# A change to a kernel

A Trainium2 kernel in raw Bass. Each change is traced through the code before it is run; then its result is given, and at the end why.

## The inputs

From the reference program:

~~~python
D_MODEL = 1024
BATCH = 1
SEQ = 1024
DEPTH = 1
D_MIX = D_MODEL
HEAD_DIM = 64
N_Q_HEADS = 8
N_KV_HEADS = 2
Q_PER_KV = N_Q_HEADS // N_KV_HEADS
D_ATTN = N_Q_HEADS * HEAD_DIM
D_CONV = D_MIX - D_ATTN
CONV_WIDTH = 31
WINDOW = 128
BLOCK = 128
N_BUCKETS = 32
MAX_EXACT = N_BUCKETS // 2
MAX_DISTANCE = 128
D_FF = int(math.ceil(8 * D_MODEL / 3 / 256) * 256)
EPS = 1e-6
D_Q = N_Q_HEADS * HEAD_DIM
D_KV = N_KV_HEADS * HEAD_DIM
D_IN = D_Q + 2 * D_KV + 2 * D_CONV
CHUNK = 64
Q_BLOCK = 128
MEM_LEN = 256
MLA_HEADS = 4
MLA_Q_RANK = 256
MLA_KV_RANK = 128
MLA_NOPE = 64
MLA_ROPE = 32
MLA_V = 128
ROPE_THETA = 10000.0
FOX_HEADS = 4
FOX_DIM = 64
CHK_HEADS = 4
CHK_DIM = 64
CHK_LEFT = 8
BAND = (CHK_LEFT + 1) * CHUNK
REL_MAX = 128
REL_SIZE = (CHUNK - 1) + REL_MAX + 1
A_WIDTH = MLA_HEADS * MLA_V
B_WIDTH = FOX_HEADS * FOX_DIM
C_WIDTH = CHK_HEADS * CHK_DIM
MIX_WIDTH = A_WIDTH + B_WIDTH + C_WIDTH
IN_WIDTH = sum(IN_SIZES)
CROSS_HEADS = 4
CROSS_DIM = 128
def setup_inputs(seed=0):
    out = dict(first_inputs(seed))
    for name, value in second_inputs(seed + 1).items():
        if name != "x":
            out[name + "_2"] = value
    return out
def setup_inputs(seed=0):
    import zlib
    import numpy as np
    out = dict(_drawn_inputs(seed))
    spreads = {}
    factors = {'attn_sinks': 8.0,
     'q_norm_2': 6.653,
     'norm_cross_2': 8.0,
     'norm_mem_2': 8.0,
     'norm_ffn_2': 2.757}
    for name, (base, spread) in spreads.items():
        noise = np.random.default_rng([zlib.crc32(name.encode()), seed]).standard_normal(out[name].shape)
        drawn = base * np.exp(spread * noise) if base else spread * noise
        out[name] = jnp.asarray(drawn.astype(out[name].dtype))
    for name, factor in factors.items():
        out[name] = (out[name] * factor).astype(out[name].dtype)
    return out
~~~

## The kernel

This version passes the check below. Parts that the changes do not touch are left out, as marked.

~~~python
import math
from contextlib import ExitStack
import numpy as np
import concourse.bass as bass
from concourse import mybir
F32 = mybir.dt.float32
F32R = mybir.dt.float32r
ACT = mybir.ActivationFunctionType
ALU = mybir.AluOpType
AX = mybir.AxisListType
S = 1024
D = 1024
NT = 8
FF = 2816
NF = FF // 128
EPS = 1e-6
NEG = -1e30
TAPS = 31
KB = 1024
class Queue:
    def __init__(self, sem):
        self.sem, self.items, self.count, self.met = sem, [], 0, {}
    def put(self, fn, *waits, inc=True):
        need = {}
        for sem, value in flat(waits):
            if self.met.get(sem.name, 0) < value:
                self.met[sem.name] = value
                need[sem.name] = (sem, value)
        if inc:
            self.count += 1
        self.items.append((list(need.values()), fn, inc))
        return (self.sem, self.count) if inc else None
    def last(self):
        return [(self.sem, self.count)] if self.count else []
    def run(self, eng):
        for need, fn, inc in self.items:
# ... lines 37 to 41 left out
class Landing:
    def __init__(self, sem):
        self.sem, self.count = sem, 0
    def start(self, queue, out, in_, *waits, **how):
        self.count += 16
        sem = self.sem
        queue.put(lambda e: e.dma_start(out, in_, **how).then_inc(sem, 16), *waits, inc=False)
        return (sem, self.count)
    def last(self):
        return [(self.sem, self.count)] if self.count else []
class Place:
    def __init__(self, ap, index=0):
        self.ap, self.index, self.free = ap, index, []
# ... lines 55 to 57 left out
    def take(self):
        self.n += 1
        return self.places[(self.n - 1) % len(self.places)]
# ... lines 61 to 74 left out
    oh1 = np.zeros((33, 383), np.float32)
# ... lines 76 to 90 left out
    ropeq = np.concatenate([cos.T, cos.T, -sin.T, sin.T], 0)
# ... lines 92 to 98 left out
def build(nc, ctx, I, out_dram):
    BASE = 16512
    RING = 5
# ... lines 102 to 108 left out
    def sb(name, shape, at, dt=F32):
        return nc.alloc_sbuf_tensor_at(name, shape, dt, offset=at)
    def big(name, shape, kb, dt=F32):
        return sb(name, shape, BIG + int(kb * KB), dt)
    def sem(name):
        return ctx.enter_context(nc.semaphore(name))
    PE, AC, DV, PL, SP = (Queue(sem("s_" + n)) for n in ("pe", "act", "dve", "pool", "sp"))
    def mark():
        return PE.last() + AC.last() + DV.last() + PL.last()
    P = ctx.enter_context(nc.psum_tensor("P", [128, 8, 512], F32))
    PF = P[:, :, :].rearrange("p b n -> p (b n)")
    banks = [Place(P[:, i, :], i) for i in range(8)]
    bank_turn = [0]
    def take_bank():
        b = banks[bank_turn[0] % 8]
        bank_turn[0] += 1
        return b
    stage = [sb(f"stage{i}", [128, 1024], off["stage"] + 4 * KB * i) for i in range(2)]
    WH = [sb(f"wh{i}", [128, 1024], off["wh"] + 4 * KB * i, F32R) for i in range(RING)]
    WL = [sb(f"wl{i}", [128, 1024], off["wl"] + 4 * KB * i, F32R) for i in range(RING)]
    AH = sb("ah", [128, 8, 1024], off["ah"], F32R)
    AL = sb("al", [128, 8, 1024], off["al"], F32R)
# ... lines 131 to 137 left out
    sinks = small("sinks", 8)
# ... lines 139 to 143 left out
    def col(n=1):
        if stat_at[0] + n > 480:
            stat_at[0] = 0
        stat_at[0] += n
        return stats[:, stat_at[0] - n:stat_at[0]]
    l_const = Landing(sem("l_const"))
    l_stage = [Landing(sem(f"l_stage{i}")) for i in range(2)]
    l_xr = [Landing(sem(f"l_xr{i}")) for i in range(2)]
    l_gb = [Landing(sem(f"l_gb{i}")) for i in range(2)]
    l_h = [Landing(sem(f"l_h{i}")) for i in range(2)]
# ... lines 154 to 160 stand in the diff
    h2 = nc.dram_tensor("h2", (S, D), F32, kind="Internal").ap()
    h3 = nc.dram_tensor("h3", (S, D), F32, kind="Internal").ap()
    h4 = nc.dram_tensor("h4", (S, D), F32, kind="Internal").ap()
    sk1 = nc.dram_tensor("sk1", (8, 128 * 384), F32, kind="Internal")
    sk2 = nc.dram_tensor("sk2", (4, 128 * 768), F32, kind="Internal")
    t_ident = l_const.start(SP, ident[:, :], I["c_ident"])
    t_nhalf = DV.put(lambda e: e.memset(nhalf[:, :], -0.5))
    def mm(out, l, r, start, stop, *waits, inc=False):
        return PE.put(lambda e: e.matmul(out, l, r, start=start, stop=stop), *waits, inc=inc)
    def mm3(out, lh, ll, rh, rl, start, stop, *waits, inc=False):
        mm(out, lh, rh, start, False, *waits)
        mm(out, lh, rl, False, False)
        return mm(out, ll, rh, False, stop, inc=inc)
    def tr(out, in_, *waits, inc=False):
        p = in_.shape[0]
        return PE.put(lambda e: e.transpose(out, in_, ident[0:p, 0:p]), t_ident, *waits, inc=inc)
    def act(out, in_, func, *waits, **kw):
        return AC.put(lambda e: e.activation(out, in_, func, **kw), *waits)
    def tt(out, a, b, op, *waits):
        return DV.put(lambda e: e.tensor_tensor(out, a, b, op), *waits)
    def ts(out, a, s1, s2, op0, op1, *waits):
        if op1 is None:
            return DV.put(lambda e: e.tensor_scalar(out, a, s1, None, op0), *waits)
        return DV.put(lambda e: e.tensor_scalar(out, a, s1, s2, op0, op1), *waits)
    def stt(out, a, s, b, op0, op1, *waits):
        return DV.put(lambda e: e.scalar_tensor_tensor(out, a, s, b, op0, op1), *waits)
    def cp(out, in_, *waits):
        return DV.put(lambda e: e.tensor_copy(out, in_), *waits)
    def inv_sqrt(v, *waits):
        r = col(v.shape[1])
        n = v.shape[1]
        return r, PL.put(lambda e: e.tensor_tensor(r, v, nhalf[:, 0:n], ALU.pow), t_nhalf, *waits)
    plan = []
    sent = [0]
    used = [0]
# ... lines 196 to 214 stand in the diff
        c = used[0]
        used[0] += 1
        while sent[0] <= c:
            send_chunk()
        k = Chunk()
        k.slot = w_slots[c % RING]
        k.hi, k.lo, k.ready = WH[c % RING], WL[c % RING], ready.pop(c)
        return k
# ... lines 223 to 225 left out
    def chunk_done(k, token):
        k.slot.free = [token]
        if sent[0] < len(plan) and sent[0] < used[0] + RING - 1:
            send_chunk()
    def cols_chunk(w, c0, nk=8, n=128):
        src = w[:, c0:c0 + n].rearrange("(k p) c -> p k c", p=128)
# ... lines 232 to 234 left out
        parts = []
# ... lines 236 to 273 left out
        src = w_uq[k * 128:(k + 1) * 128, :].rearrange("p (h c) -> p h c", h=4)
        for a, b, at in ((0, 96, 0), (80, 96, 96), (64, 80, 112)):
# ... lines 276 to 288 left out
    col_ready = [[] for _ in range(NT)]
    col_free = [[] for _ in range(NT)]
    def turn_in(src, n, t, k0, *waits):
        made, last = [], None
        for g in range(0, n, 4):
            w = min(4, n - g)
            b = take_bank()
            for j in range(w):
                last = tr(b.ap[:, 128 * j:128 * j + 128], src[:, 128 * (g + j):128 * (g + j) + 128],
                          b.free, *waits, inc=(j == w - 1))
            made += split_in(b, w, AH[:, k0 + g:k0 + g + w, 128 * t:128 * t + 128],
                             AL[:, k0 + g:k0 + g + w, 128 * t:128 * t + 128], last, col_free[t])
        col_ready[t] = col_ready[t] + made
        return last
    def split_in(b, w, hi, lo, *waits):
        v = b.ap[:, 0:128 * w].rearrange("p (k c) -> p k c", k=w)
        t_hi = act(hi, v, ACT.Copy, *waits)
        t_lo = tt(lo, v, hi.bitcast(F32), ALU.subtract, t_hi, *waits)
        b.free = [t_lo]
        return [t_hi, t_lo]
    pending = []
    def flush():
        while pending:
            pending.pop(0)()
    def feature_unit(k, lhs, nk, rhs, th, b, *waits):
        for i in range(nk):
            lh, ll = lhs(i)
            rh, rl = rhs(i)
            tok = mm3(b.ap, lh, ll, rh, rl, i == 0, i == nk - 1, k.ready, b.free, *waits, inc=(i == nk - 1))
# ... lines 318 to 362 stand in the diff
            self.after = list(after)
            self.t_gb = [None, None]
# ... lines 365 to 377 left out
        def keep(self, t, b, tok, *waits):
            t_m = cp(M0[t][:, :], b.ap, tok, self.after, *waits)
# ... lines 380 to 398 left out
        def b(self, t, b, tok):
            H, X = HT[t % 2], XR[t % 2]
            h = H.ap
            if self.g_post is not None:
# ... lines 403 to 406 left out
                t_h = tt(h[:, :], h[:, :], X.ap[:, :], ALU.add, t_u, self.t_x[t])
            else:
                tt(h[:, 0:512], M0[t][:, :], X.ap[:, 0:512], ALU.add, self.m0[t], self.t_x[t], H.free)
                t_h = tt(h[:, 512:], b.ap, X.ap[:, 512:], ALU.add, tok)
                b.free = [t_h]
# ... lines 412 to 418 stand in the diff
            t_v = ts(v, s, 1.0 / D, EPS, ALU.mult, ALU.add, t_s)
            self.r2[t] = inv_sqrt(v, t_v)
# ... lines 421 to 435 stand in the diff
            ks = order[j]
            tail = 2 if j == 0 else min(8, len(ks))
            held = []
# ... lines 439 to 460 left out
            for t in range(NT):
# ... lines 462 to 467 left out
                if j == 0:
                    passage.keep(t, banks[t], tok, *keep_waits)
                    if t == NT - 1:
                        for k in chunks:
                            chunk_done(k, tok)
                        if extra:
# ... lines 474 to 499 stand in the diff
        return rs, act(dst, src, ACT.Exp, t_nm, *waits, bias=nm, accum_out=rs)
    SGT = [sb(f"sg{i}", [128, 512], off["sg"] + 2 * KB * i) for i in range(2)]
    SGR = Ring([Place(t) for t in SGT])
    oh1 = big("oh1", [33, 383], 20)
    rb1 = big("rb1", [33, 8], 22)
    oh2a = big("oh2a", [128, 767], 24)
    oh2b = big("oh2b", [64, 767], 28)
    rb2a = big("rb2a", [128, 4], 32)
    rb2b = big("rb2b", [64, 4], 32.5)
    ones_row = DV.put(lambda e: e.memset(rb1[32:33, :], 1.0))
    cw = big("cw", [34, 512], 33)
    x0 = [Place(big(f"x0_{i}", [128, 1024], at)) for i, at in enumerate((56, 60, 64, 68, 80, 84))]
    l_x0 = l_xr + l_h + l_out
    n0 = [Place(big(f"n0_{i}", [128, 1024], 4 * i)) for i in range(4)]
    t_x0 = {}
    def load0(t):
# ... lines 516 to 538 stand in the diff
        s, v = col(), col()
        t_s = act(N.ap[:, :], X.ap[:, :], ACT.Square, t_x0[t], N.free, accum_out=s)
        t_v = ts(v, s, 1.0 / D, EPS, ALU.mult, ALU.add, t_s)
        stat0[t] = inv_sqrt(v, t_v)
    def norm0(t):
        X, N = x0[t % 6], n0[t % 4]
        r, t_r = stat0[t]
        t_n = stt(N.ap[:, :], X.ap[:, :], r, GB[1][:, :], ALU.mult, ALU.mult, t_r, t_g0)
# ... lines 547 to 562 stand in the diff
            square0(t + 2)
    def turn0(t):
        n0[t % 4].free = [turn_in(n0[t % 4].ap, 8, t, 0, t_n0[t])]
# ... lines 566 to 586 stand in the diff
    hp = big("hp", [128, 4, 1054], 36)
    acc = big("acc", [128, 4, 1024], 52.5)
# ... lines 589 to 596 left out
        t_m = tr(b.ap[:, 34 * c:34 * c + 34], cw[0:34, 128 * c:128 * c + 128], t_misc, b.free, inc=(c == 3))
    t_cw = cp(cwt[:, :, :], b.ap[:, 0:136].rearrange("p (c w) -> p c w", c=4), t_m)
    b.free = [t_cw]
    first = []
    t_hp0 = DV.put(lambda e: e.memset(hp[:, :, 0:30], 0.0))
    t_nsink = ts(nsink[:, :], sinks[:, :], -1.0, None, ALU.mult, None, t_misc)
    taps = []
    def tap_steps(c, t_h):
        state = [None]
        def step(w):
            def go():
                src = hp[:, c, w:w + 1024]
                if w == 0:
                    state[0] = ts(acc[:, c, :], src, cwt[:, c, 0:1], cwt[:, c, 31:32], ALU.mult, ALU.add,
                                  t_h, t_cw, t_hp0, first)
# ... lines 612 to 618 stand in the diff
    prod = Ring([Place(big(f"prod{i}", [128, 512], 80.5 + 2 * i)) for i in range(3)])
    ptaps = []
    p_acc = [None, None]
    def pool_taps(t_h):
        def step(w, hf):
            def go():
                src, dst = hp[:, 0, w + 512 * hf:w + 512 * hf + 512], acc[:, 0, 512 * hf:512 * hf + 512]
                if w == 0:
                    p_acc[hf] = act(dst, src, ACT.Identity, t_h, t_cw, t_hp0, first, scale=cwt[:, 0, 0:1],
                                    bias=cwt[:, 0, 31:32])
                    return
                g = prod.take()
                t_p = act(g.ap[:, :], src, ACT.Copy, g.free, first, scale=cwt[:, 0, w:w + 1])
                p_acc[hf] = PL.put(lambda e: e.tensor_tensor(dst, dst, g.ap[:, :], ALU.add), t_p, p_acc[hf])
                g.free = [p_acc[hf]]
            return go
        ptaps.extend(step(w, hf) for w in range(TAPS) for hf in range(2))
    def spare():
        some_taps(4)
        for _ in range(min(3, len(ptaps))):
            ptaps.pop(0)()
    for c in range(4):
# ... lines 641 to 646 left out
        def glu(th, b, tok):
            g, t_g = sg[th]
            t = tt(hp[:, c, 30 + 512 * th:542 + 512 * th], b.ap, g.ap[:, :], ALU.mult, tok, t_g)
# ... lines 650 to 656 stand in the diff
            first += mark() + l_xr[0].last() + l_xr[1].last() + l_sk[0].last() + l_sk[1].last()
            t_b1 = l_bias.start(SP, b1[:, :, :], bass.AP(sk1, 127, [[383, 128], [128 * 384, 8], [1, 256]]), first)
            pool_taps(t_hc)
        else:
            tap_steps(c, t_hc)
    t_kz = []
# ... lines 663 to 667 left out
    def k_out(th, b, tok):
        cs = slice(512 * th, 512 * th + 512)
        t = []
        for g in range(2):
            for s_ in range(2):
                o, i = kp1[64 * s_:64 * s_ + 64, 2 * g + s_, cs], b.ap[64 * g:64 * g + 64, :]
# ... lines 674 to 686 stand in the diff
            b = take_bank()
            for j in range(4):
                t = 4 * g + j
                t_m = tr(b.ap[:, 128 * j:128 * j + 128], v1t[:, 128 * t:128 * t + 128], t_vt, b.free, inc=(j == 3))
            t_c = act(v1[:, 4 * g:4 * g + 4, :], b.ap.rearrange("p (t d) -> p t d", t=4), ACT.Copy, t_m, first)
# ... lines 692 to 695 left out
    def q_out(m):
        def go(th, b, tok):
            t = act(q1[:, m, 512 * th:512 * th + 512], b.ap, ACT.Copy, tok, first, scale=0.125)
            t_q1[m] = t
# ... lines 700 to 709 stand in the diff
    def attention(steps, scores, soft, turn, values):
        n = len(steps)
# ... lines 712 to 728 left out
    later = []
# ... lines 730 to 736 left out
    st = {}
    steps1 = [(n, g) for n in range(NT) for g in range(4)]
    def sc1(i):
        n, g = steps1[i]
        W = 128 if n == 0 else 256
# ... lines 742 to 747 left out
        st[i] = {"W": W, "sc": t_m}
# ... lines 749 to 761 left out
        b.free = [t_x]
        t_n = stt(nm, mx, -1.0, nsink[:, 2 * g:2 * g + 2], ALU.mult, ALU.min, t_x, t_nsink)
# ... lines 764 to 778 left out
        s.free = [t_m]
        o, v = pt.ap[:, 0:2 * nb, :], b.ap[:, 0:256 * nb].rearrange("p (k c) -> p k c", c=128)
        t_c = cp(o, v, t_m, pt.free) if i % 3 == 0 else act(o, v, ACT.Copy, t_m, pt.free)
        b.free = [t_c]
        d["pt"] = t_c
    def va1(i):
# ... lines 785 to 794 left out
        pt.free = [t_m]
        if g == 3:
# ... lines 797 to 803 left out
            def turn_y():
                bank_turn[0] = 7
# ... lines 806 to 838 stand in the diff
            for j in range(4):
                t_m = tr(b.ap[:, 128 * j:128 * j + 128], yc1[4 * th + j].ap[:, 128 * c:128 * c + 128], t_y, b.free,
                         inc=(j == 3))
            t_s = act(g.ap[:, :], b.ap, ACT.Silu, t_m, g.free, bias=cwt[:, c, 33:34], scale=cwt[:, c, 32:33])
            b.free = [t_s]
            cs = slice(512 * th, 512 * th + 512)
            t_hi = act(ZH[:, c, cs], g.ap[:, :], ACT.Copy, t_s, done1)
# ... lines 846 to 856 stand in the diff
            v = lambda i: (k.hi[:, 128 * i:128 * i + 128], k.lo[:, 128 * i:128 * i + 128])
            b = take_bank()
            cs = slice(512 * th, 512 * th + 512)
            tok = feature_unit(k, v, 4, lambda i: (ZH[:, i, cs], ZL[:, i, cs]), th, b, [t_z[th, c] for c in range(4)])
            hi, lo = AH[:, 4 + m, cs], AL[:, 4 + m, cs]
            t_hi = act(hi, b.ap, ACT.Copy, tok, col_free[0])
            t_lo = tt(lo, b.ap, hi.bitcast(F32), ALU.subtract, t_hi, col_free[0])
            b.free = [t_lo]
# ... lines 865 to 871 stand in the diff
    eight = [list(range(8))] * 2
    token_stage(eight, lambda j, p: p, lambda j, p, t: col_ready[t], pas)
    ff_big = big("ff", [128, NF, 1024], 0)
    def ffn(x, g_post, g_pre, h, final=False):
        nonlocal pas
        t_ff = {}
        held = {}
        first_in = mark() + l_h[0].last() + l_h[1].last()
        class Split:
# ... lines 881 to 925 stand in the diff
                spent = flatten([split.made[a] for a in range(14, 22)])
                p = self.pas = Passage.__new__(Passage)
# ... lines 928 to 964 left out
            def d(self, t):
                self.p.d(t)
# ... lines 967 to 975 left out
    ckp = big("ckp", [128, 4, 1024], 24)
# ... lines 977 to 980 left out
    yc = big("yc", [128, 8, 256], 62.5)
    gout = sb("gout", [128, 1024], off["sg"])
    fqp = big("fqp", [128, 4, 1024], 70.5)
    fkp = big("fkp", [128, 4, 1024], 16)
    CH = big("ch", [128, 3, 1024], 32, F32R)
    CL = big("cl", [128, 3, 1024], 44, F32R)
# ... lines 987 to 989 left out
    t_cq, t_ck = [], []
    def cq_out(m):
        def go(th, b, tok):
            t_cq.append(act(cq[:, m, 512 * th:512 * th + 512], b.ap, ACT.Copy, tok, in0, scale=0.125))
            return [t_cq[-1]]
        return go
    def pair_out(dst, m, toks, scale, waits):
        def go(th, b, tok):
            t = []
            for s_ in range(2):
                t.append(act(dst[64 * s_:64 * s_ + 64, 2 * m + s_, 512 * th:512 * th + 512],
                             b.ap[64 * s_:64 * s_ + 64, :], ACT.Copy, tok, waits, scale=scale))
# ... lines 1002 to 1014 stand in the diff
            b = take_bank()
            for p in range(8):
                k, ii = ks[p // 2], p % 2
# ... lines 1018 to 1027 stand in the diff
        t_fv[t] = act(fv[:, t, :], b.ap[:, 0:256], ACT.Copy, tok, in1)
        t_cv[t] = act(cv[:, t, :], b.ap[:, 256:512], ACT.Copy, tok, in1)
        return [t_cv[t]]
    token_group(512, fvcv_out)
    def heads_attention(kind, q, k, v, nh, dv, width, p_ring, pt_ring, o_ring, finish, t_q, t_k, t_v, began):
        steps = [(i, h) for i in range(NT) for h in range(nh)]
        st, rows = {}, {}
        pairs = [(0, 1), (2, 3)]
        tb = Ring([banks[4], banks[5]])
        def sc(x):
            i, h = steps[x]
            a, b = width(i)
            W = b - a
# ... lines 1041 to 1113 left out
    def group_norm(o, n, g0, junk, t_o, *waits):
        s, v = col(), col()
        t_s = act(junk, o, ACT.Square, t_o, *waits, accum_out=s)
        t_v = ts(v, s, 1.0 / n, EPS, ALU.mult, ALU.add, t_s)
        r, t_r = inv_sqrt(v, t_v)
        return r, t_r
    in2 = mark()
    t_yc = {}
    def chunk_finish(i, o, t_o, x):
        r, t_r = group_norm(o.ap[:, :], 256, 768, yc[:, i, :], t_o, in2)
        t_yc[i] = stt(yc[:, i, :], o.ap[:, :], r, gout[:, 768:1024], ALU.mult, ALU.mult, t_r, t_gout)
        o.free = [t_yc[i]]
# ... lines 1126 to 1129 left out
    bank_turn[0] = 0
# ... lines 1131 to 1144 left out
    def narrow_out(t, b, tok):
        T = tt_ring[t % 2]
# ... lines 1147 to 1150 left out
        t_s = act(T.ap[:, 0:256], b.ap[:, 0:256], ACT.Square, tok, w, accum_out=sq[:, 0:1])
        t_s2 = act(T.ap[:, 256:384], b.ap[:, 256:384], ACT.Square, tok, w, accum_out=sq[:, 1:2])
        t_a = ts(v[:, 0:1], sq[:, 0:1], 1.0 / 256, EPS, ALU.mult, ALU.add, t_s)
        t_b = ts(v[:, 1:2], sq[:, 1:2], 1.0 / 128, EPS, ALU.mult, ALU.add, t_s2)
        r, t_r = inv_sqrt(v, t_a, t_b)
# ... lines 1156 to 1160 left out
        t1 = tt(T.ap[:, 448:480], ra[:, 0, :], ra[:, 1, :], ALU.add, ta, tb1, tb2, w)
        t2 = stt(T.ap[:, 0:256], b.ap[:, 0:256], r[:, 0:1], gq[:, 0:256], ALU.mult, ALU.mult, t_r, t_rk)
        t3 = stt(T.ap[:, 256:384], b.ap[:, 256:384], r[:, 1:2], gq[:, 256:384], ALU.mult, ALU.mult)
# ... lines 1164 to 1183 left out
    tok = token_group(420, narrow_out)
# ... lines 1185 to 1189 left out
        for dst in (fqp, fkp):
# ... lines 1191 to 1194 left out
    t1 = ts(fl[:, :], fl[:, :], fbias[0:4, 0:1], None, ALU.add, None, in4, t_fb)
    t2 = stt(z1[:, :], fl[:, :], -1.0, fl[:, :], ALU.mult, ALU.max, t1, in4)
    t3 = act(z1[:, :], z1[:, :], ACT.Exp, t2, scale=-1.0)
# ... lines 1198 to 1202 left out
    for h in range(4):
        z = 64 * (1 - h % 2)
# ... lines 1205 to 1218 stand in the diff
    SQ = [Place(big(f"sq3_{i}", [128, 256], 56 + i)) for i in range(2)]
    in5 = mark() + [t_aug]
    for q_ in SQ:
        q_.free = list(in5)
    def fox_finish(i, o, t_o, x):
        sq = SQ[i % 2]
        r, t_r = group_norm(o.ap[:, :], 256, 512, sq.ap[:, 0:256], t_o, sq.free)
        t_y = stt(o.ap[:, :], o.ap[:, :], r, gout[:, 512:768], ALU.mult, ALU.mult, t_r, t_gout)
        sq.free = [t_r]
# ... lines 1228 to 1234 left out
    bank_turn[0] = 0
    for t in range(NT):
        col_free[t] = mark()
    in6 = mark()
    mq = big("mq", [128, 4, 1024], 56)
# ... lines 1240 to 1246 stand in the diff
    t_mz = [DV.put(lambda e: e.memset(mk[96:128, :, :], 0.0), in6), DV.put(lambda e: e.memset(mq[96:128, :, :], 0.0), in6)]
    for h in range(4):
# ... lines 1249 to 1251 left out
    for h in range(4):
        for th in range(2):
            b = take_bank()
            cs = slice(512 * th, 512 * th + 512)
            tok = feature_unit(k, lambda i: (k.hi[:, 512 * i + 128 * h:512 * i + 128 * h + 128],
                                             k.lo[:, 512 * i + 128 * h:512 * i + 128 * h + 128]), 2,
# ... lines 1258 to 1265 stand in the diff
    k = next_chunk()
    for h in range(4):
        for th in range(2):
# ... lines 1269 to 1277 left out
    for t in range(NT):
        b = take_bank()
# ... lines 1280 to 1286 stand in the diff
    in7 = mark()
    p4 = [Place(big(f"p4_{i}", [128, 1024], 24 + 4 * i)) for i in range(3)]
# ... lines 1289 to 1292 left out
        q_.free = list(in7)
    def mla_finish(i, o, t_o, x):
        sq = SQ4[i % 2]
        r, t_r = group_norm(o.ap[:, :], 512, 0, sq.ap[:, :], t_o, sq.free)
        t_y = stt(o.ap[:, :], o.ap[:, :], r, gout[:, 0:512], ALU.mult, ALU.mult, t_r, t_gout)
        sq.free = [t_r]
# ... lines 1299 to 1305 left out
    bank_turn[0] = 0
# ... lines 1307 to 1316 left out
    def xq_out(m):
        def go(th, b, tok):
            t_xq.append(act(xq[:, m, 512 * th:512 * th + 512], b.ap, ACT.Copy, tok, in8, scale=128 ** -0.5))
# ... lines 1320 to 1333 stand in the diff
        t_s = act(memn[i][:, :], memx[i][:, :], ACT.Square, t_g, in9, accum_out=s)
# ... lines 1335 to 1341 stand in the diff
            for j in range(4):
                kk = 4 * g + j
                t_m = tr(b.ap[:, 128 * j:128 * j + 128], memn[i][:, 128 * kk:128 * kk + 128], t_n[i], b.free,
# ... lines 1345 to 1351 stand in the diff
        b = take_bank()
        for i in range(8):
            tok = mm3(b.ap[:, 0:256], k.hi[:, 128 * i:128 * i + 128], k.lo[:, 128 * i:128 * i + 128], MH[:, i, :],
                      ML[:, i, :], i == 0, i == 7, k.ready, b.free, t_mh, inc=(i == 7))
        t0 = act(xk[:, m, :], b.ap[:, 0:256], ACT.Copy, tok, in8)
        b.free = [t0]
# ... lines 1358 to 1369 left out
        t0 = cp(xv[:, t, :], vb[t].ap, tok, in8)
# ... lines 1371 to 1385 left out
    bank_turn[0] = 0
# ... lines 1387 to 1407 left out
        for need, fn, inc in SP.items:
# ... lines 1409 to 1434 left out
~~~

## The check

Each version is built for the chip and then run in the instruction-level simulator with its race detector on. The run must end, and the outputs must be finite and agree with the reference within bounds. A version can fail by a data race, a semaphore race, a deadlock, NaN or inf, wrong values, a read of memory that it has not written, or a refusal by the build. The simulator fills memory that was never written with NaN and refuses most reads of bytes that still belong to an earlier tile. The race detector takes semaphore waits and drains, with what follows from them, as order. Queue order serves between TensorE's matmuls and transposes, except in the row-tile case below; on another engine it does not order a compute instruction's write after an earlier compute instruction's read, whatever the distance. It also counts as data races, when nothing orders them, two engines on one PSUM bank and 32-partition quadrant, reads included; two matmuls from different row tiles of one tiling mode into one bank and quadrant; and two Pool instructions in which different Q7 cores both read or both write the same 16 partitions, the cores being counted from each operand's start partition. A wait on an engine's compute instruction covers its earlier compute instructions. Most reads of SBUF or PSUM bytes last written under another tensor's name are refused, padding included.

## Change 1, to the kernel above

~~~diff
--- before.py
+++ after.py
@@ -154,7 +154,7 @@
     l_bias = Landing(sem("l_bias"))
     l_sk = [Landing(sem(f"l_sk{i}")) for i in range(2)]
     l_aug = Landing(sem("l_aug"))
-    l_out = [Landing(sem(f"l_out{i}")) for i in range(2)]
+    l_out = [Landing(sem(f"l_out{i}")) for i in range(4)]
     l_misc = Landing(sem("l_misc"))
     l_mem = Landing(sem("l_mem"))
     h1 = nc.dram_tensor("h1", (S, D), F32, kind="Internal").ap()
@@ -196,19 +196,25 @@
     w_slots = [Place(None, i) for i in range(RING)]
     s_slots = [Place(stage[i], i) for i in range(2)]
     ready = {}
+    landed = {}
+    def load_chunk():
+        c = len(landed)
+        if c < len(plan):
+            st = s_slots[c % 2]
+            for dst, src in plan[c][1]:
+                landed[c] = l_stage[c % 2].start(SP, dst(st.ap), src, st.free)
     def send_chunk():
         c = sent[0]
         sent[0] += 1
-        n, parts = plan[c]
+        n = plan[c][0]
         st, sl = s_slots[c % 2], w_slots[c % RING]
-        for dst, src in parts:
-            t_in = l_stage[c % 2].start(SP, dst(st.ap), src, st.free)
         i = sl.index
-        t_hi = act(WH[i][:, 0:n], st.ap[:, 0:n], ACT.Copy, t_in, sl.free)
+        t_hi = act(WH[i][:, 0:n], st.ap[:, 0:n], ACT.Copy, landed[c], sl.free)
         t_lo = PL.put(lambda e: e.tensor_tensor(WL[i][:, 0:n], st.ap[:, 0:n], WH[i][:, 0:n].bitcast(F32), ALU.subtract),
-                      t_in, t_hi, sl.free)
+                      landed[c], t_hi, sl.free)
         st.free = [t_hi, t_lo]
         ready[c] = [t_hi, t_lo]
+        load_chunk()
     class Chunk:
         pass
     def next_chunk():
@@ -318,45 +324,31 @@
         return tok
     def act_cols(th, nk=8):
         return lambda i: (AH[:, i, 512 * th:512 * th + 512], AL[:, i, 512 * th:512 * th + 512])
-    def feature_tile(evac, between=None):
-        k = next_chunk()
-        v = lambda i: (k.hi[:, 128 * i:128 * i + 128], k.lo[:, 128 * i:128 * i + 128])
-        for th in range(2):
-            if th == 1:
-                flush()
-            b = take_bank()
-            tok = feature_unit(k, v, 8, act_cols(th), th, b, [col_ready[t] for t in range(4 * th, 4 * th + 4)])
-            if th == 1:
-                chunk_done(k, tok)
-            b.free = flatten(evac(th, b, tok))
-            if between:
-                between()
-        return tok
     def flatten(tokens):
         return list(flat([tokens]))
-    def feature_pair(evacs, between=None):
-        ks = [next_chunk(), next_chunk()]
+    def feature_group(evacs, between=None):
+        ks = [next_chunk() for _ in evacs]
         for th in range(2):
             if th == 1:
                 flush()
             for k, evac in zip(ks, evacs):
                 v = lambda i, k=k: (k.hi[:, 128 * i:128 * i + 128], k.lo[:, 128 * i:128 * i + 128])
                 b = take_bank()
-                tok = feature_unit(k, v, 8, act_cols(th), th, b, [col_ready[t] for t in range(4 * th, 4 * th + 4)])
+                half = range(4 * th, 4 * th + 4)
+                tok = feature_unit(k, v, 8, act_cols(th), th, b, [col_ready[t] for t in half])
+                for t in half:
+                    col_free[t] = [tok]
+                b.free = flatten(evac(th, b, tok))
                 if th == 1:
                     chunk_done(k, tok)
-                b.free = flatten(evac(th, b, tok))
                 if between:
                     between()
         return tok
-    def all_cols_read(tok):
-        for t in range(NT):
-            col_free[t] = [tok]
     M0 = [big(f"m0_{t}", [128, 512], 56 + 2 * t) for t in range(NT)]
     GB = [big(f"gb{i}", [128, 1024], 72 + 4 * i) for i in range(2)]
     XR = [Place(big(f"xr{i}", [128, 1024], 80 + 4 * i)) for i in range(2)]
     HT = [Place(big(f"ht{i}", [128, 1024], 4 * i)) for i in range(2)]
-    XN = [Place(big(f"xn{i}", [128, 1024], 8 + 4 * i)) for i in range(2)]
+    XN = [Place(big(f"xn{i}", [128, 1024], at)) for i, at in enumerate((8, 12, 56, 60))]
     class Passage:
         def __init__(self, x, g_post, g_pre, h, final=False, after=(), xfree=()):
             self.x, self.h, self.final, self.g_post = x, h, final, g_post
@@ -412,7 +404,7 @@
             X.free = [t_h]
             self.load(t + 2)
             s, v = col(), col()
-            t_s = act(XN[t % 2].ap[:, :], h[:, :], ACT.Square, t_h, XN[t % 2].free, accum_out=s)
+            t_s = act(XN[t % 4].ap[:, :], h[:, :], ACT.Square, t_h, XN[t % 4].free, accum_out=s)
             H.free = [t_s]
             if self.h is not None:
                 H.free.append(l_h[t % 2].start(AC, self.h[128 * t:128 * t + 128, :], h[:, :], t_h))
@@ -421,15 +413,15 @@
             self.t_h[t] = t_h
         def c(self, t):
             r, t_r = self.r2[t]
-            X, H = XN[t % 2], HT[t % 2]
+            X, H = XN[t % 4], HT[t % 2]
             self.t_xn[t] = stt(X.ap[:, :], H.ap[:, :], r, GB[1][:, :], ALU.mult, ALU.mult, t_r, self.t_gb[1])
             H.free.append(self.t_xn[t])
             if self.final:
-                X.free = [l_out[t % 2].start(SP, out_dram[128 * t:128 * t + 128, :], X.ap[:, :], self.t_xn[t])]
+                X.free = [l_out[t % 4].start(SP, out_dram[128 * t:128 * t + 128, :], X.ap[:, :], self.t_xn[t])]
         def d(self, t):
             if not self.final:
                 col_ready[t] = []
-                XN[t % 2].free = [turn_in(XN[t % 2].ap, 8, t, 0, self.t_xn[t])]
+                XN[t % 4].free = [turn_in(XN[t % 4].ap, 8, t, 0, self.t_xn[t])]
     def token_stage(order, slot, col_tok, passage, extra=None, keep_waits=()):
         last_use = {}
         for j in range(2):
@@ -474,26 +466,24 @@
                             for p in range(body, len(ks)):
                                 extra.used(j, p, tok)
                 else:
-                    if t == NT - 1:
-                        for k in chunks:
-                            chunk_done(k, tok)
                     col_free[t] = [tok]
                     passage.a(t, banks[t], tok)
-                    if t >= 2:
-                        bank_turn[0] = t - 2
-                        passage.d(t - 2)
+                    if t >= 3:
+                        bank_turn[0] = t - 3
+                        passage.d(t - 3)
                     if t >= 1:
                         passage.c(t - 1)
                     passage.b(t, banks[t], tok)
         passage.c(NT - 1)
+        for k in chunks:
+            chunk_done(k, tok)
         bank_turn[0] = 0
         def tail_turn(t):
-            bank_turn[0] = 2 * (t - 5)
+            bank_turn[0] = 2 * (t - 4)
             passage.d(t)
-            bank_turn[0] = 6
         if not passage.final:
-            pending.append(lambda: tail_turn(6))
-            pending.append(lambda: tail_turn(7))
+            for t in range(5, NT):
+                pending.append(lambda t=t: tail_turn(t))
         run_ahead()
     def softmax_rows(src, dst, n, nm, t_nm, waits=(), scale=1.0):
         rs = col()
@@ -516,23 +506,6 @@
         if t < NT:
             p = x0[t % 6]
             t_x0[t] = l_x0[t % 6].start(SP, p.ap[:, :], I["x"][128 * t:128 * t + 128, :], p.free)
-    load0(0)
-    t_g0 = l_gb[1].start(SP, GB[1][:, :], I["mix_pre_g"].partition_broadcast(128))
-    for t in range(1, 6):
-        load0(t)
-    for t in range(2):
-        send_chunk()
-    l_misc.start(SP, cw[0:31, :], I["conv_dw"])
-    for i, name in enumerate(("conv_dw_b", "conv_ln_g", "conv_ln_b")):
-        l_misc.start(SP, cw[31 + i:32 + i, :], I[name].rearrange("(a n) -> a n", a=1))
-    l_misc.start(SP, oh1[:, :], I["c_oh1"])
-    l_misc.start(SP, rb1[0:32, :], I["rel_bias"])
-    l_misc.start(SP, oh2a[:, :], I["c_oh2"][0:128, :])
-    l_misc.start(SP, oh2b[:, :], I["c_oh2"][128:192, :])
-    rel2 = I["rel_bias_2"][0]
-    l_misc.start(SP, rb2a[:, :], rel2[:, 0:128].rearrange("h r -> r h"), allow_slow_non_contiguous=True)
-    l_misc.start(SP, rb2b[:, :], rel2[:, 128:192].rearrange("h r -> r h"), allow_slow_non_contiguous=True)
-    t_misc = l_misc.start(SP, sinks[:, :], I["attn_sinks"].partition_broadcast(128))
     stat0 = {}
     def square0(t):
         X, N = x0[t % 6], n0[t % 4]
@@ -547,16 +520,39 @@
         X.free = [t_n]
         load0(t + 6)
         return t_n
-    square0(0)
-    square0(1)
+    load0(0)
+    t_g0 = l_gb[1].start(SP, GB[1][:, :], I["mix_pre_g"].partition_broadcast(128))
+    for t in range(1, 4):
+        load0(t)
+    load_chunk()
+    load_chunk()
+    for t in range(4, 6):
+        load0(t)
+    l_misc.start(SP, cw[0:31, :], I["conv_dw"])
+    for i, name in enumerate(("conv_dw_b", "conv_ln_g", "conv_ln_b")):
+        l_misc.start(SP, cw[31 + i:32 + i, :], I[name].rearrange("(a n) -> a n", a=1))
+    l_misc.start(SP, oh1[:, :], I["c_oh1"])
+    l_misc.start(SP, rb1[0:32, :], I["rel_bias"])
+    l_misc.start(SP, oh2a[:, :], I["c_oh2"][0:128, :])
+    l_misc.start(SP, oh2b[:, :], I["c_oh2"][128:192, :])
+    rel2 = I["rel_bias_2"][0]
+    l_misc.start(SP, rb2a[:, :], rel2[:, 0:128].rearrange("h r -> r h"), allow_slow_non_contiguous=True)
+    l_misc.start(SP, rb2b[:, :], rel2[:, 128:192].rearrange("h r -> r h"), allow_slow_non_contiguous=True)
+    t_misc = l_misc.start(SP, sinks[:, :], I["attn_sinks"].partition_broadcast(128))
+    t_n0 = {}
+    for t in range(3):
+        square0(t)
+    t_n0[0] = norm0(0)
     for t in range(4):
-        t_n = norm0(t)
-        if t < 2:
-            square0(t + 2)
-        n0[t % 4].free = [turn_in(n0[t % 4].ap, 8, t, 0, t_n)]
+        if t + 1 < 4:
+            t_n0[t + 1] = norm0(t + 1)
+        n0[t].free = [turn_in(n0[t].ap, 8, t, 0, t_n0[t])]
+        if t == 0:
+            square0(3)
+        if t in (0, 2):
+            send_chunk()
     square0(4)
     square0(5)
-    t_n0 = {}
     for t in range(4, NT):
         t_n0[t] = norm0(t)
         if t < 6:
@@ -566,21 +562,20 @@
     for t in range(4, NT):
         pending.append(lambda t=t: turn0(t))
     def bias_tables():
-        for h in range(8):
+        b, g = take_bank(), SGR.take()
+        t_m = mm(b.ap[0:8, 0:383], rb1[0:33, :], oh1[:, :], True, True, t_misc, ones_row, b.free, inc=True)
+        t_c = cp(g.ap[0:8, 0:383], b.ap[0:8, 0:383], t_m, g.free)
+        b.free = [t_c]
+        g.free = [l_sk[0].start(SP, bass.AP(sk1, 0, [[128 * 384, 8], [384, 128], [1, 383]]),
+                               g.ap[0:8, 0:383].unsqueeze(1).to_broadcast([8, 128, 383]), t_c)]
+        for i, (a, n) in enumerate(((0, 512), (512, 255))):
             b, g = take_bank(), SGR.take()
-            t_m = mm(b.ap[:, 0:383], rb1[0:33, h:h + 1].to_broadcast([33, 128]), oh1[:, :], True, True,
-                     t_misc, ones_row, b.free, inc=True)
-            t_c = cp(g.ap[:, 0:383], b.ap[:, 0:383], t_m, g.free)
+            mm(b.ap[0:4, 0:n], rb2a[:, :], oh2a[:, a:a + n], True, False, t_misc, b.free)
+            t_m = mm(b.ap[0:4, 0:n], rb2b[:, :], oh2b[:, a:a + n], False, True, inc=True)
+            t_c = cp(g.ap[0:4, 0:n], b.ap[0:4, 0:n], t_m, g.free)
             b.free = [t_c]
-            g.free = [l_sk[h % 2].start(SP, bass.AP(sk1, h * 128 * 384, [[384, 128], [1, 383]]), g.ap[:, 0:383], t_c)]
-        for h in range(4):
-            for a, n in ((0, 512), (512, 255)):
-                b, g = take_bank(), SGR.take()
-                mm(b.ap[:, 0:n], rb2a[:, h:h + 1].to_broadcast([128, 128]), oh2a[:, a:a + n], True, False, t_misc, b.free)
-                t_m = mm(b.ap[:, 0:n], rb2b[:, h:h + 1].to_broadcast([64, 128]), oh2b[:, a:a + n], False, True, inc=True)
-                t_c = cp(g.ap[:, 0:n], b.ap[:, 0:n], t_m, g.free)
-                b.free = [t_c]
-                g.free = [l_sk[(a > 0)].start(SP, bass.AP(sk2, h * 128 * 768 + a, [[768, 128], [1, n]]), g.ap[:, 0:n], t_c)]
+            g.free = [l_sk[1].start(SP, bass.AP(sk2, a, [[128 * 768, 4], [768, 128], [1, n]]),
+                                   g.ap[0:4, 0:n].unsqueeze(1).to_broadcast([4, 128, n]), t_c)]
     q1 = big("q1", [128, 4, 1024], 0)
     kp1 = big("kp1", [128, 4, 1024], 16)
     v1 = big("v1", [128, 8, 128], 32)
@@ -612,7 +607,12 @@
                 else:
                     state[0] = stt(acc[:, c, :], src, cwt[:, c, w:w + 1], acc[:, c, :], ALU.mult, ALU.add, state[0])
             return go
-        taps.extend(step(w) for w in range(TAPS))
+        more = [step(w) for w in range(TAPS)]
+        mixed = []
+        while taps or more:
+            mixed += taps[0:1] + more[0:1]
+            del taps[0:1], more[0:1]
+        taps.extend(mixed)
     def some_taps(n):
         for _ in range(min(n, len(taps))):
             taps.pop(0)()
@@ -650,7 +650,7 @@
             g.free = [t]
             t_hc.append(t)
             return [t]
-        feature_pair([gate, glu], spare)
+        feature_group([gate, glu], spare)
         if c == 0:
             bias_tables()
             t_skew = l_sk[0].last() + l_sk[1].last()
@@ -674,13 +674,13 @@
                 t.append(act(o, i, ACT.Copy, tok, first))
         t_k1.extend(t)
         return t
-    feature_tile(k_out, spare)
+    feature_group([k_out], spare)
     t_vt = []
     def v_out(th, b, tok):
         t = act(v1t[:, 512 * th:512 * th + 512], b.ap, ACT.Copy, tok, first)
         t_vt.append(t)
         return [t]
-    feature_tile(v_out, spare)
+    feature_group([v_out], spare)
     t_v1 = []
     def v_turn():
         for g in range(2):
@@ -700,10 +700,9 @@
             return [t]
         return go
     for m in range(4):
-        tok = feature_tile(q_out(m), spare)
+        feature_group([q_out(m)], spare)
         if m == 0:
             v_turn()
-    all_cols_read(tok)
     while ptaps:
         ptaps.pop(0)()
     pooled = p_acc + [g.free for g in prod.places]
@@ -806,33 +805,35 @@
                 col_ready[n] = []
                 o1.free = [turn_in(o1.ap, 4, n, 0, t_o)]
             later.append((i + 3, turn_y))
+    yc1 = [Place(big(f"yc1_{i}", [128, 512], 36 + 2 * i)) for i in range(NT)]
+    t_y = {}
+    def conv_norm(tb):
+        some_taps(len(taps))
+        b, y = banks[7], yc1[tb].ap
+        for c in range(4):
+            t_m = tr(b.ap[:, 128 * c:128 * c + 128], acc[:, c, 128 * tb:128 * tb + 128], conv_done(), b.free, inc=(c == 3))
+        bs, mv, v = col(6), col(2), col()
+        t_c = act(y[:, :], b.ap, ACT.Copy, t_m, conv_done())
+        b.free = [t_c]
+        t_b = DV.put(lambda e: e.bn_stats(bs, y[:, :]), t_c)
+        t_a = DV.put(lambda e: e.bn_aggr(mv, bs), t_b)
+        t_v = ts(v, mv[:, 1:2], EPS, None, ALU.add, None, t_a)
+        r, t_r = inv_sqrt(v, t_v)
+        t_y[tb] = ts(y[:, :], y[:, :], mv[:, 0:1], r, ALU.subtract, ALU.mult, t_r)
+    def conv_done():
+        if "t" not in t_y:
+            t_y["t"] = DV.last() + AC.last() + flatten(p_acc)
+        return t_y["t"]
+    for tb in range(NT):
+        later.append((13 + 2 * tb, lambda tb=tb: conv_norm(tb)))
     attention(steps1, sc1, so1, tu1, va1)
     bank_turn[0] = 0
     for i in range(2):
         SGR.places[i].free = o1s[i].free
-    some_taps(len(taps))
-    t_conv = DV.last() + flatten(p_acc)
     done1 = mark()
     ZH = big("zh", [128, 4, 1024], 0, F32R)
     ZL = big("zl", [128, 4, 1024], 16, F32R)
-    yc1 = [Place(big(f"yc1_{i}", [128, 512], (68.5, 70.5, 72.5, 74.5, 76.5, 78.5, 80.5, 82.5)[i])) for i in range(8)]
     t_z = {}
-    ln_bank, ln_stat = {}, {}
-    def ln_stats(tb):
-        b = ln_bank[tb] = take_bank()
-        for c in range(4):
-            t_m = tr(b.ap[:, 128 * c:128 * c + 128], acc[:, c, 128 * tb:128 * tb + 128], t_conv, b.free, inc=(c == 3))
-        bs, mv, v = col(6), col(2), col()
-        t_b = DV.put(lambda e: e.bn_stats(bs, b.ap), t_m)
-        t_a = DV.put(lambda e: e.bn_aggr(mv, bs), t_b)
-        t_v = ts(v, mv[:, 1:2], EPS, None, ALU.add, None, t_a)
-        ln_stat[tb] = (mv, *inv_sqrt(v, t_v))
-    def ln_norm(tb):
-        b, y = ln_bank[tb], yc1[tb]
-        mv, r, t_r = ln_stat[tb]
-        t_y = ts(y.ap[:, :], b.ap, mv[:, 0:1], r, ALU.subtract, ALU.mult, t_r, done1)
-        b.free = [t_y]
-        return t_y
     def ln_back(th, t_y):
         for c in range(4):
             b, g = take_bank(), SGR.take()
@@ -846,11 +847,7 @@
             t_lo = tt(ZL[:, c, cs], g.ap[:, :], ZH[:, c, cs].bitcast(F32), ALU.subtract, t_hi)
             g.free = [t_lo]
             t_z[th, c] = [t_hi, t_lo]
-    for tb in range(NT):
-        ln_stats(tb)
-    t_y0 = [ln_norm(tb) for tb in range(4)]
-    ln_back(0, t_y0)
-    t_y1 = [ln_norm(tb) for tb in range(4, 8)]
+    ln_back(0, [t_y[tb] for tb in range(4)])
     pws = [next_chunk() for _ in range(4)]
     for th in range(2):
         for m, k in enumerate(pws):
@@ -865,7 +862,7 @@
             for t in range(4 * th, 4 * th + 4):
                 col_ready[t] = col_ready[t] + [t_hi, t_lo]
             if th == 0 and m == 0:
-                ln_back(1, t_y1)
+                ln_back(1, [t_y[tb] for tb in range(4, 8)])
             if th == 1:
                 chunk_done(k, tok)
     pas = Passage(I["x"], I["mix_post_g"], I["ffn_pre_g"], h1, after=mark())
@@ -881,45 +878,56 @@
             free = {}
             made = {}
             done = 0
+            early = {}
             def __call__(self, j, p):
                 at = p if j == 0 else 14 + p
                 goal = min(at + 5, NF if j == 0 else NF + 14)
                 while self.done < goal:
                     self.one(self.done)
                     self.done += 1
+            def part(self, f, s, a, b, w):
+                t_hi = act(AH[:, s, a:b], ff_big[:, f, a:b], ACT.Copy, t_ff[f], w)
+                t_lo = tt(AL[:, s, a:b], ff_big[:, f, a:b], AH[:, s, a:b].bitcast(F32), ALU.subtract, t_hi, w)
+                return [t_hi, t_lo]
+            def begin(self):
+                for f in range(2):
+                    self.early[f] = self.part(f, f, 0, 512, col_free[0])
             def one(self, at):
-                f = at % NF
-                s = at % 8
-                w = self.free.get(s, col_free[0])
-                t_hi = act(AH[:, s, :], ff_big[:, f, :], ACT.Copy, t_ff[f], w)
-                t_lo = tt(AL[:, s, :], ff_big[:, f, :], AH[:, s, :].bitcast(F32), ALU.subtract, t_hi, w)
-                self.made[at] = [t_hi, t_lo]
+                f, s = at % NF, at % 8
+                if at in self.early:
+                    self.made[at] = [self.early[at], self.part(f, s, 512, 1024, col_free[4])]
+                else:
+                    self.made[at] = [self.part(f, s, 0, 1024, self.free.get(s, col_free[0] + col_free[4]))] * 2
             def used(self, j, p, tok):
                 at = p if j == 0 else 14 + p
                 self.free[at % 8] = [tok]
-        for m in range(NF):
+        split = Split()
+        def pair_of(m):
             sg = {}
             def gate(th, b, tok):
                 g = SGR.take()
                 sg[th] = (g, act(g.ap[:, :], b.ap, ACT.Silu, tok, g.free))
+                if m == NF - 1 and th == 1:
+                    split.begin()
                 return [sg[th][1]]
             def up(th, b, tok):
                 g, t_g = sg[th]
-                if "mark" not in held and (m or th):
+                if "mark" not in held and th:
                     held["mark"] = mark() + l_h[0].last() + l_h[1].last()
                 w = held.get("mark", first_in)
                 t = tt(ff_big[:, m, 512 * th:512 * th + 512], b.ap, g.ap[:, :], ALU.mult, tok, t_g, w)
                 g.free = [t]
                 t_ff.setdefault(m, []).append(t)
                 return [t]
-            tok = feature_pair([gate, up])
-        all_cols_read(tok)
-        split = Split()
+            return [gate, up]
+        feature_group(pair_of(0) + pair_of(1))
+        for m in range(2, NF):
+            feature_group(pair_of(m))
         split(0, 0)
         def slot(j, p):
             return (p if j == 0 else 14 + p) % 8
         def col_tok(j, p, t):
-            return split.made[p if j == 0 else 14 + p]
+            return split.made[p if j == 0 else 14 + p][t // 4]
         class Later:
             pas = None
             def begin(self):
@@ -1002,13 +1010,12 @@
             toks.extend(t)
             return t
         return go
-    feature_pair([cq_out(0), cq_out(1)])
+    feature_group([cq_out(0), cq_out(1)] + [pair_out(ckp, m, t_ck, 1.0, in0) for m in range(2)])
     in1 = mark() + l_h[0].last() + l_h[1].last()
     t_gout = l_gb[0].start(SP, gout[:, :], I["out_norm_2"][0].partition_broadcast(128), in1)
     t_b2 = l_bias.start(SP, b2[:, :, :], bass.AP(sk2, 127, [[767, 128], [128 * 768, 4], [1, 640]]), in1, t_skew)
     t_b2m = [DV.put(lambda e: e.memset(b2[0:64, :, 576:640], NEG), t_b2),
              DV.put(lambda e: e.memset(b2[64:128, :, 0:64], NEG), t_b2)]
-    feature_pair([pair_out(ckp, m, t_ck, 1.0, in0) for m in range(2)])
     def token_group(width, evac, take=None):
         ks = [next_chunk() for _ in range(4)]
         for t in range(NT):
@@ -1018,10 +1025,10 @@
                 tok = mm3(b.ap[:, 0:width], AH[:, p, 128 * t:128 * t + 128], AL[:, p, 128 * t:128 * t + 128],
                           k.hi[:, width * ii:width * ii + width], k.lo[:, width * ii:width * ii + width], p == 0,
                           p == 7, k.ready, b.free, col_ready[t], inc=(p == 7))
-            if t == NT - 1:
-                for k in ks:
-                    chunk_done(k, tok)
+            col_free[t] = [tok]
             b.free = flatten(evac(t, b, tok))
+        for k in ks:
+            chunk_done(k, tok)
         return tok
     t_cv, t_fv = {}, {}
     def fvcv_out(t, b, tok):
@@ -1205,14 +1212,15 @@
         l_aug.start(SP, fqp[z + 1:z + 2, h, :], z1[h:h + 1, :], t8, t_fz)
         t_aug = l_aug.start(SP, fkp[z:z + 1, h, :], fl[h:h + 1, :], t8, t_fz)
     t_fq, t_fk = [], []
-    feature_pair([pair_out(fqp, m, t_fq, 0.125, in3) for m in range(2)])
-    tok = feature_pair([pair_out(fkp, m, t_fk, 1.0, in3) for m in range(2)])
-    all_cols_read(tok)
+    feature_group([pair_out(fqp, m, t_fq, 0.125, in3) for m in range(2)] +
+                  [pair_out(fkp, m, t_fk, 1.0, in3) for m in range(2)])
     bank_turn[0] = 0
+    def turn_yc(t):
+        bank_turn[0] = 7
+        col_ready[t] = []
+        turn_in(yc[:, t, :], 2, t, 6, t_yc[t])
     for t in range(NT):
-        col_ready[t] = []
-    for t in range(NT):
-        t_m = turn_in(yc[:, t, :], 2, t, 6, t_yc[t])
+        later.append((3 + 3 * t, lambda t=t: turn_yc(t)))
     p3 = [Place(sb(f"p3_{i}", [128, 1024], off["ah"] + 4 * KB * i)) for i in range(3)]
     pt3 = [Place(sb(f"pt3_{i}", [128, 8, 128], off["al"] + 4 * KB * i)) for i in range(2)]
     o3 = [Place(big(f"o3_{i}", [128, 256], 58 + i)) for i in range(2)]
@@ -1240,7 +1248,7 @@
     mk = big("mk", [128, 4, 1024], 72)
     mv_ = big("mv", [128, 8, 512], 8)
     ropeq = big("ropeq", [128, 1024], 0)
-    rtmp = big("rtmp", [128, 512], 24)
+    rtmp = [Place(big(f"rtmp{i}", [128, 512], 24 + 2 * i)) for i in range(2)]
     t_rq = l_mem.start(SP, ropeq[64:128, :], I["c_ropeq"], in6)
     lat_t = flatten([list(x) for x in lat])
     MS = 96 ** -0.5
@@ -1258,8 +1266,10 @@
                                lambda i: (CH[:, i, cs], CL[:, i, cs]), th, b, lat_t)
             t0 = act(mq[0:64, h, cs], b.ap[0:64, :], ACT.Copy, tok, in6, scale=MS)
             t1 = stt(mq[64:96, h, cs], b.ap[64:96, :], MS, ropeq[64:96, cs], ALU.mult, ALU.mult, tok, t0, t_rq, in6)
-            t2 = stt(rtmp[64:96, :], b.ap[96:128, :], MS, ropeq[96:128, cs], ALU.mult, ALU.mult, t1)
-            t3 = tt(mq[64:96, h, cs], mq[64:96, h, cs], rtmp[64:96, :], ALU.add, t1, t2)
+            g = rtmp[th]
+            t2 = stt(g.ap[64:96, :], b.ap[96:128, :], MS, ropeq[96:128, cs], ALU.mult, ALU.mult, t1, g.free, in6)
+            t3 = PL.put(lambda e, o=mq[64:96, h, cs], r=g.ap[64:96, :]: e.tensor_tensor(o, o, r, ALU.add), t1, t2)
+            g.free = [t3]
             b.free = [t2]
             t_mq += [t0, t3]
     chunk_done(k, tok)
@@ -1280,7 +1290,7 @@
         cs = slice(128 * t, 128 * t + 128)
         tok = mm3(b.ap.rearrange("p (h c) -> p h c", h=4), CH[:, 2, cs], CL[:, 2, cs], vh, vl, True, True, b.free,
                   k.ready, lat_t, inc=True)
-        t0 = cp(mv_[:, t, :], b.ap, tok, in6)
+        t0 = act(mv_[:, t, :], b.ap, ACT.Copy, tok, in6)
         b.free = [t0]
         t_mv.append(t0)
     chunk_done(k, tok)
@@ -1320,14 +1330,14 @@
             return [t_xq[-1]]
         return go
     in9 = in8 + stored()
-    memx = [big(f"memx{i}", [128, 1024], 60 + 4 * i) for i in range(2)]
-    gmem = big("gmem", [128, 1024], 68)
+    memx = [big(f"memx{i}", [128, 1024], 64 + 4 * i) for i in range(2)]
+    gmem = big("gmem", [128, 1024], 80)
     memn = [big(f"memn{i}", [128, 1024], 72 + 4 * i) for i in range(2)]
     for i in range(2):
         l_mem.start(SP, memx[i][:, :], I["mem_2"][0][128 * i:128 * i + 128, :], in9)
     t_g = l_mem.start(SP, gmem[:, :], I["norm_mem_2"][0].partition_broadcast(128), in9)
     t_mh = []
-    feature_pair([xq_out(0), xq_out(1)])
+    feature_group([xq_out(m) for m in range(4)])
     t_n = []
     for i in range(2):
         s, v = col(), col()
@@ -1335,7 +1345,6 @@
         t_v = ts(v, s, 1.0 / D, EPS, ALU.mult, ALU.add, t_s)
         r, t_r = inv_sqrt(v, t_v)
         t_n.append(stt(memn[i][:, :], memx[i][:, :], r, gmem[:, :], ALU.mult, ALU.mult, t_r))
-    tok = feature_pair([xq_out(2), xq_out(3)])
     for i in range(2):
         for g in range(2):
             b = take_bank()
@@ -1345,7 +1354,6 @@
                          inc=(j == 3))
             t_mh += split_in(b, 4, MH[:, 4 * g:4 * g + 4, 128 * i:128 * i + 128],
                              ML[:, 4 * g:4 * g + 4, 128 * i:128 * i + 128], t_m, in8)
-    all_cols_read(tok)
     t_xk, t_xv = [], []
     for m in range(4):
         k = next_chunk()
~~~

### Trace

1. Hunks in order.
 - `l_out` goes from 2 to 4 landings.
 - `load_chunk`/`landed` split the weight DMA from its conversion (`stage`, `l_stage`, `WH`, `WL`).
 - `feature_group` replaces `feature_tile`/`feature_pair` and sets `col_free` per half. `XN` has 4 places, at 8, 12, 56 and 60 KB.
 - `Passage` uses `t % 4` for `XN` and `l_out`, and in `token_stage` `d` lags by 3. The tail turns become 5, 6 and 7 on banks 2..7.
 - The start-up order of `square0`, `norm0`, `send_chunk` and the loads changes.
 - `bias_tables` makes 3 small matmuls and 3 broadcasting DMAs (`sk1`, `sk2`, `l_sk`, `SGR`).
 - Taps are interleaved. `conv_norm` moves into attention, with `yc1` at 36 KB and bank 7.
 - `Split` starts early on two half slots. The first two ffn pairs form one group.
 - Layer 2: groups of four, `turn_yc` in `later`, two `rtmp` places with a Pool add, `mv_` copied by ACT, and moved `memx`/`gmem`.

2. `l_out`: `l_x0 = l_xr + l_h + l_out` has 8 entries but is indexed by `t % 6`, so the same six are used. In the final passage tile 4 reuses `XN[0]`, whose `X.free` holds the `l_out[0]` token of tile 0. One DMA per landing is in flight.

3. Weight loads: two `load_chunk()` calls land chunks 0 and 1. `send_chunk` for c=0 uses `landed[0]`, sets `st.free`, and loads chunk 2 into stage 0 behind `[t_hi, t_lo]`. Generally `landed` has c+2 entries when chunk c is sent, up to the end of `plan`. Could chunk 2 increment `l_stage[0]` while a wait for chunk 0 is open? Both readers have waited for chunk 0 before their tokens fire, and chunk 2's DMA waits on those tokens. Closed.

4. Ring of 5 with groups of four: with u chunks used before the group, the `chunk_done` limit gives sent ≤ u+4. In the group `next_chunk` sends at most u+3, whose slot was chunk u-2, already done. The first `chunk_done(u)` sends at most u+4, whose slot held u-1. Later ones advance together. Closed. The hidden `run_ahead` lines are left out.

5. `XN[2]` covers `M0[0]` and `M0[1]`; `XN[3]` covers `M0[2]` and `M0[3]`. The square of tile 2 waits for `t_h` of tile 2, after DVE consumed M0[0] and M0[1]. Tile 3's square waits for a `t_h` that reads M0[3]. At t=4 `XN[0]` was freed by `d(0)` at t=3; at t=7 `XN[3]` by `d(3)` at t=6. At t=3 `d(0)` takes banks 0 and 1, whose `b(0)` and `b(1)` are already issued; at t=7 `d(4)` takes banks 4 and 5. The tail turns wait on `b.free`. Closed for the printed lines; the address of `cq`, written before the flush in layer 2, is left out.

6. Start-up: squares 0, 1, 2, then `norm0(0)`. At t=0, `norm0(1)`, turn 0, `square0(3)`; at t=2, `norm0(3)` finds `stat0[3]`. `square0(4)` writes `n0[0]` after its turn token. `square0(6)` comes at t=4, after `norm0(0)` called `load0(6)`. Closed.

7. `bias_tables`, operands: `rb1[0:33, :]` as lhsT [33, 8] and `oh1` [33, 383] give [8, 383]. `t_misc` and `ones_row` cover every row. The DMA source repeats 128 times in a middle dimension; the Trainium skill's DMA page lets a source repeat, and the destination names each element once. The `sk1` contents equal the old ones. Shapes are sound.

8. `bias_tables`, semaphores. `SGR` has two places. `gate` for c=0 runs twice, and `g, t_g = sg[th]` shows one place per half, although the `take` itself lies in left-out lines. If each takes one, the bias calls take place 0, 1, 0.
 - DMA 1: place 0, `g.free = (l_sk[0], 16)`.
 - DMA 2: place 1, i=0, `g.free = (l_sk[1], 16)`.
 - DMA 3: place 0, i=1, `g.free = (l_sk[1], 32)`.
 Does anything hold DMA 3 until DMA 2 has landed? Its copy waits for `t_m` and `g.free`, which is `(l_sk[0], 16)`, DMA 1. DMA 3 waits only for `t_c`. Nothing names `(l_sk[1], 16)`, so DMAs 2 and 3 can both be in flight on `l_sk[1]`.

9. Does any engine wait for the middle value 16? The next use of place 1 is the next `SGR.take()`, for `gate` at c=1, th=0, whose ACT write must wait on `g.free = [(l_sk[1], 16)]`. `Queue.put` drops it only if ACT has already met that semaphore at 16 or more. `first += ... l_sk[1].last()` carries 32, but ACT sees `first` in `pool_taps` steps, which run in `spare()` after that evacuation; `t_b1` waits on SP. Chunk conversions wait only on stage and slot tokens. So ACT waits for ≥ 16 while up to 32 can arrive. If the take parity were opposite, place 0 would carry the 16 and be the next taken; the outcome is the same.

10. Would order on SP save it? The Trainium skill's DMA page says that two DMAs in flight on one semaphore can fill each other's count, and that DMAs of one issuing engine do not complete in FIFO order. Engine completions of DMA 3 can meet the wait for 16 while DMA 2 is still reading place 1. The old code alternated: `l_sk[h % 2]` for `sk1`, then `l_sk[(a > 0)]` for `sk2`, in step with the two places. Each next DMA on a semaphore followed a copy that had waited for the previous one. The new pairing of places and semaphores breaks that. This is a finding.

11. Conv: the interleave keeps each channel's tap order and the `state[0]` waits. `yc1` at 36..52 KB lies on `hp`; its first write waits for `conv_done()`, which holds DVE, ACT and Pool tokens after all taps. `bn_stats`, `bn_aggr` and the normalisation wait on each other. Bank 7 is guarded by `b.free`. How `attention` walks an unsorted `later` is left out.

12. ffn: `begin` at the last pair's th=1 writes columns 0..511 behind `col_free[0]`, the th=0 token of `up`; the remaining matmuls read 512..1023. `made[..][t // 4]` picks the right half. Writes to f=0 and f=1 at th=0 touch only the `HT` bytes, which `first_in` covers; `held["mark"]` follows the flush. Closed.

13. Layer 2: the `rtmp` places alternate with th, and `g.free` holds the Pool token. The Pool add uses SBUF only, partitions 64..95 throughout. `mv_` by ACT reads PSUM legally. `memx` at 64..72 and `memn` at 72..80 are disjoint from `gmem` at 80..84; DVE waits for `t_g` through ACT's square.

14. Ranking: the met-first fault is the wait for `l_sk[1] >= 16` with DMAs 2 and 3 unordered, present on every build since no wait separates them. The bytes of the `SGR` place are exposed as a consequence, but the root is a wait that different increments can meet. The forecast is a semaphore race at the bias tables.

Verdict before the run: it fails with a semaphore race (chance of passing: 13 in 100).

### Result

The version failed with a semaphore race.

~~~text
SemaphoreRace: Activation (I-12653) waits for semaphore $116 l_sk1 >= 16, which can be met by SP (I-19345) (incremented it to 16) and also by SP (I-19347) (incremented it to 32): on hardware the wait may pass after either.
~~~

## Trying a fix

Steps 8 to 10 found this: Activation I-12653 is likely the c=1 gate write into the second bias place, waiting for l_sk1 >= 16; SP I-19345 is DMA 2, and I-19347 is DMA 3, which raises it to 32. The semaphores must alternate with the places.

~~~diff
--- before.py
+++ after.py
@@ -575,5 +575,5 @@
             t_c = cp(g.ap[0:4, 0:n], b.ap[0:4, 0:n], t_m, g.free)
             b.free = [t_c]
-            g.free = [l_sk[1].start(SP, bass.AP(sk2, a, [[128 * 768, 4], [768, 128], [1, n]]),
+            g.free = [l_sk[1 - i].start(SP, bass.AP(sk2, a, [[128 * 768, 4], [768, 128], [1, n]]),
                                    g.ap[0:4, 0:n].unsqueeze(1).to_broadcast([4, 128, n]), t_c)]
     q1 = big("q1", [128, 4, 1024], 0)
~~~

DMA 3 now raises l_sk0 from 16 to 32, and its copy has already waited for l_sk0 >= 16 through g.free. DMA 2 alone raises l_sk1, so 16 is its final value. t_skew and first read last() of both and stay complete. The patch adds no space or new wait. What remains is a fault that this one hid, chiefly where cq, the hidden attention lines or the larger XN set meet left-out code. Chance of passing: 70 in 100.

The patched version failed with a data race.

~~~text
RaceCondition: Serialization hazard (Pool instruction with Q7 core 0 reading SBUF partitions 64-79 then Pool instruction with Q7 core 4 reading SBUF partitions 64-79): the earlier instruction is Pool instruction #257 and engine Pool is only synchronized with Pool instructions through #255 when the current instruction issues; two Q7 cores both reading, or both writing, the same 16 SBUF partitions at the same time can corrupt data and hang the Pool engine (seen on trn2 hardware). Make the Pool engine wait for the earlier instruction's completion before it issues the current one.
Earlier instruction:
I-18886 :  PL TensorTensor wait:S[s_dve]>=994 out=[dt.float32@mq_168_set+265728:[[4096, 32], [1, 512]]] in=[dt.float32@mq_168_set+265728:[[4096, 32], [1, 512]], dt.float32@rtmp1_173_set+32768:[[512, 32], [1, 512]]] op=AluOpType.add  update:S[s_pool]++1
Current instruction:
[cut]
~~~

### A second try, on top of the first

The l_sk1 race is gone; a fault it hid now shows. I-18886 (Pool #257) is the add into mq for h=3, th=1: 265728 = 64 * 4096 + 3 * 1024 + 512. Change 1 moved this add to Pool. Its operands start at partition 64, so core 0 reads 64-79. Eight adds make #250 to #257, and the last t2 waited through rtmp1's g.free for #255. The current instruction is cut; it is likely the WL conversion that chunk_done(k, tok) sends right after the loop, since sent is used + 3 there. It starts at partition 0, so core 4 reads 64-79. Its waits landed[c], t_hi and sl.free do not cover #257. It must wait for Pool's own last token. Placed in send_chunk, that wait also guards every other chunk conversion that follows an offset Pool operand.

~~~diff
--- before.py
+++ after.py
@@ -212,5 +212,5 @@
         t_hi = act(WH[i][:, 0:n], st.ap[:, 0:n], ACT.Copy, landed[c], sl.free)
         t_lo = PL.put(lambda e: e.tensor_tensor(WL[i][:, 0:n], st.ap[:, 0:n], WH[i][:, 0:n].bitcast(F32), ALU.subtract),
-                      landed[c], t_hi, sl.free)
+                      landed[c], t_hi, sl.free, PL.last())
         st.free = [t_hi, t_lo]
         ready[c] = [t_hi, t_lo]
~~~

PL.last() is taken before put counts the conversion, so it names the s_pool count of the last add, #257, and covers both outstanding adds. The wait is for an earlier instruction in the same queue, so it cannot deadlock, and later s_pool increments are ordered after it. Pool instructions behind the conversion inherit the order. The risk is that the cut instruction is another Pool one, or that left-out lines or the later memory and output stages hide a further fault. Chance of passing: 71 in 100.

The patched version passed the check.

The runs confirm both faults: each message went with its patch, and the last version passed, though it was not run on a chip. The `gate` write in the first cause was a guess at left-out lines. The second message is cut before its current instruction, so that this is the `WL` conversion was an inference; the pass after a wait added only there bears it out. "must alternate" and "must wait for Pool's own last token" say too much: a third landing, or a wait on `t3`, would also do. `PL.last()` adds more order than needed: every conversion now waits for the Pool instruction before it, whatever partitions the two start at.

## Why change 1 failed

A wait for a count must not be meetable by an increment ordered neither after the wait nor after the increments it counts. The old kernel alternated `l_sk[h % 2]` and `l_sk[(a > 0)]` in step with the two places, so each next store on a semaphore followed a copy that had waited for the previous one. The Trainium skill's DMA page describes the same hazard on a chip: shared counts can pass early, so ACT could overwrite a source still being read.

The second fault has its own rule. In a Pool compute instruction the Q7 cores are counted from the operand's start partition, so two instructions with different starts can bring two cores to the same 16 partitions, and queue order does not keep them apart. Before the change this add was a DVE instruction, `tt(mq[64:96, h, cs], ...)`, and the weight conversion beside it on Pool started at partition 0.

The trace in hindsight. The forecast before the first run was right, and steps 8 to 10 decided it.

Step 13 is incomplete: "The Pool add uses SBUF only, partitions 64..95 throughout" is true, but the step leaves out which cores do the work. The second run showed that fault, which the first one had hidden; waiting for the last Pool token before the weight conversion closed it.

Step 1 miscounts: `bias_tables` issues five matmuls for three PSUM results, since each `sk2` piece takes one from `rb2a` and one from `rb2b`. Step 5 says that tile 3's `t_h` reads M0[3]; in the printed `else` branch the DVE instruction before `t_h` reads it, and the wait on `t_h` covers that one, so the conclusion stands.

The place parity in step 8 rested on left-out lines, as it said; the first message settles which semaphore is waited on. The doubts about `cq` and `later` in steps 5 and 11 are settled only as far as the patched version's pass.

To carry over. When DMAs that shared semaphores in step with a ring of buffers are merged or reduced in number, list place, semaphore and count for each, and check that a second DMA on one semaphore is held until the first has landed whenever an intermediate count is waited on. When an instruction moves to Pool, compare its operands' start partitions with those of the Pool instructions around it, and check that a wait orders any two in which different cores read, or different cores write, the same 16 partitions.
